# A change to a kernel

A Trainium2 kernel in raw Bass. Each change is traced through the code before it is run; then its result is given, and at the end why.

## The inputs

From the reference program:

~~~python
D_MODEL = 1024
BATCH = 1
SEQ = 512
DEPTH = 2
DEC_BATCH = 8
DEC_SEQ = 8
PAST_LEN = 1024
PAGE_SIZE = 128
N_A_LAYERS = DEPTH // 2
N_B_LAYERS = DEPTH - N_A_LAYERS
D_RNN = D_MODEL
N_LRU_BLOCKS = 8
LRU_BLOCK = D_RNN // N_LRU_BLOCKS
CONV_WIDTH = 4
LRU_C = 8.0
N_HEADS = 8
HEAD_DIM = D_MODEL // (2 * N_HEADS)
V_DIM = 2 * HEAD_DIM
D_FF = 2816
ROPE_THETA = 10000.0
Q_BLOCK = 128
NORM_EPS = 1e-6
N_ADA = 9
kernel_name = "yoco_hawk_diff_attn_macaron_adaln"
~~~

The reference program's inputs, by name, type and shape:

~~~text
x_prompt: float32 [1, 512, 1024]
x_sample: float32 [8, 8, 1024]
c_prompt: float32 [1, 1024]
c_sample: float32 [8, 1024]
state_conv: float32 [1, 8, 3, 1024]
state_h: float32 [1, 8, 1024]
cache_k: float32 [80, 128, 8, 2, 64]
cache_v: float32 [80, 128, 8, 128]
page_table: int32 [8, 8]
ada_w: float32 [2, 1024, 9216]
ada_b: float32 [2, 9216]
norm_g: float32 [2, 3, 1024]
ffn_w_gu: float32 [2, 2, 1024, 5632]
ffn_w_d: float32 [2, 2, 2816, 1024]
a_w_in: float32 [1, 1024, 2048]
a_conv_w: float32 [1, 4, 1024]
a_conv_b: float32 [1, 1024]
a_w_rg: float32 [1, 8, 128, 128]
a_b_rg: float32 [1, 1024]
a_w_ig: float32 [1, 8, 128, 128]
a_b_ig: float32 [1, 1024]
a_lambda: float32 [1, 1024]
a_w_out: float32 [1, 1024, 1024]
kv_ada_w: float32 [1024, 2048]
kv_ada_b: float32 [2048]
kv_norm_g: float32 [1024]
w_kv: float32 [1024, 2048]
b_w_q: float32 [1, 1024, 1024]
b_lambda: float32 [1, 4, 64]
b_subln_g: float32 [1, 128]
b_w_o: float32 [1, 1024, 1024]
final_g: float32 [1024]
~~~

## The kernel

This version passes the check below. Parts that the changes do not touch are left out, as marked.

~~~python
from contextlib import ExitStack
import math
import numpy as np
import concourse.bass as bass
from concourse import mybir
F32 = mybir.dt.float32
F32R = mybir.dt.float32r
I32 = mybir.dt.int32
ALU = mybir.AluOpType
ACT = mybir.ActivationFunctionType
AXX = mybir.AxisListType.X
P = 128
D_MODEL = 1024
SEQ = 512
DEC_BATCH = 8
DEC_SEQ = 8
PAST_LEN = 1024
PAGE = 128
N_HEADS = 8
HEAD_DIM = 64
# ... lines 21 to 27 left out
KT = D_MODEL // P
FT = D_FF // P
S_TOK = DEC_BATCH * DEC_SEQ
T = SEQ + S_TOK
TH = T // 2
PB = SEQ - TH
NC_ = 1 + DEC_BATCH
N_PAGES = PAST_LEN // PAGE
# ... lines 36 to 38 left out
TC = TPAD - PADS
TCH = TC // 2
S0 = SEQ + PADS
UNIT = 8 * 256
# ... lines 43 to 51 stand in the diff
N_MOD_TILES = 2 * ADA_TILES + 2 * KT
CONST = {}
_at = 0
for _name, _n in (("ident", P), ("ones", P), ("cond", KT * NC_), ("ada_b", N_MOD_TILES), ("norm_g", 6 * KT),
# ... lines 56 to 71 left out
CREDITS = {"k_out0": 16, "k_out1": 16, "v_out0": 16, "v_out1": 16, "w_done": 2, "w_lo": 2, "s0_free": 2,
           "s1_free": 2,
           "res_tmp": 1, "h_lo": 2,
           "rg_conv": NCV, "rg_scan": 2 * NSC, "rg_gate": NGA, "gates_done": 2, "rope_done": 2, "v_turned": 1,
           "v_ready": 2, "p_ready": 1, "att_ready": 2, "tp_done": 1, "attT_ready": 1, "pv_done": 8, "o_evac": 1,
           "nmx_ready": 1, "kg_done": 2, "ss_full": 1, "sp_ready": 1, "c_ready": 1, "at_done": 1,
           "at_ready": 1, "pvs_done": 1, "os_picked": 1, "os_evac": 1}
def trunk(nc, consts, xT, page_table, ada_w, w_gu, w_d8, w_d6, w_in, w_gate, w_out, w_kv, w_q, w_o, k_cache, v_cache,
          yT, conv_out, h_out, kT_out, v_prompt, v_sample):
    plan = []
    count = {"u": 0, "norm": 0, "stat": 1, "h": 0, "res": 0, "rope": 0}
    def stage(kind, units=0, **more):
        plan.append({"kind": kind, "units": units, **count, **more})
        count["u"] += units
    def norm(**more):
# ... lines 87 to 96 left out
        norm(sh=tile0 + 8 * chunk0, sc=tile0 + 8 * chunk0 + 8, g=CONST["norm_g"][0] + 8 * (3 * layer + 2 * which))
        first = 0
        for c, tiles in enumerate(CHUNKS):
            stage("up", tiles, src=w_gu[2 * layer + which], row=first)
# ... lines 101 to 106 left out
        norm(sh=tile0, sc=tile0 + 8, g=g)
# ... lines 108 to 114 left out
    stage("kv", 8, src=w_kv, row=0)
    count["rope"] += 8
    ffn(1, 0)
    mixer_norm(L1_TILE0 + 24, CONST["norm_g"][0] + 8 * 4)
    stage("q", 4, src=w_q, row=0)
    count["rope"] += 8
    stage("attention")
    count["h"] += 8
    down(src=w_o, k=8, sums=True, last=False, loaded=2, gate=(L1_TILE0 + 40, 1.0))
    ffn(1, 1)
    stage("final")
# ... lines 126 to 131 stand in the diff
        cst = sb("cst", [P, N_CONST])
        x = sb("x", [P, KT, T])
        raw = [sb(f"raw{j}", [P, UNIT]) for j in range(2)]
        w_hi = [sb("w_hi0", [P, 8, 256], F32R)]
        w_lo = [sb("w_lo0", [P, 8, 256], F32R)]
        mods = sb("mods", [P, N_MOD_TILES, NC_])
# ... lines 138 to 140 left out
        sg = [sb(f"sg{j}", [P, T]) for j in range(2)]
# ... lines 142 to 162 left out
        sums = [small[:, 168:170], small[:, 170:172]]
# ... lines 164 to 207 left out
        R = region
        hh_hi, hh_lo, h_hi, h_lo = R["hh_hi"], R["hh_lo"], R["h_hi"], R["h_lo"]
# ... lines 210 to 226 left out
        ps = ctx.enter_context(nc.psum_tensor("ps", [P, 8, 512], F32))
# ... lines 228 to 241 left out
        sems = {}
# ... lines 243 to 246 left out
        for name in ("cst_in", "x_in", "pt_in", "cond_ready", "setup_done", "setup_exp", "setup_step", "raw_full0",
                     "raw_full1", "w_hi", "out0_full", "ada_full", "pro_full", "ada_done", "ada_rows", "ada_evac",
                     "cst_late", "gate_ready", "c_zero", "os_rows", "rg_gelu", "ada_turned", "sq_full", "sq_sum",
                     "sq_last", "half_full", "res_half", "sums_full", "rstd_ready", "ln_ready", "mod_ready", "norm_t",
                     "norm_hi", "norm_lo", "norm_sv", "norm_sx", "norm_shi", "norm_s", "hh_free", "y_ready", "out_y",
                     "h_hi", "gw_full0", "gw_full1", "rope_swap", "rope_t2",
                     "kh_full0", "kh_full1", "vh_full0", "vh_full1", "sc_full", "masked",
# ... lines 254 to 259 stand in the diff
        def count(name, n):
            return n + CREDITS.get(name, 0)
        def credit(eng, *names):
# ... lines 263 to 266 left out
        def _(sp):
            credit(sp, "k_out0", "k_out1", "v_out0", "v_out1")
            sp.dma_start(cst[:, 0:LATE], consts[:, 0:LATE]).then_inc(sems["cst_in"], 16)
            sp.dma_start(x[:, :, :], xT).then_inc(sems["x_in"], 16)
# ... lines 271 to 276 stand in the diff
                for t in range(GROUP):
                    sp.dma_start(tile[:, t, :, :].rearrange("p k n -> p (k n)"), ada_w[GROUP * g + t])\
                        .then_inc(sems[full], 16)
            def unit_load(src, row, u, j):
                sp.wait_ge(sems["w_lo"], u - 1 + CREDITS["w_lo"])
                sp.dma_start(raw[j][:, 0:src.shape[-1]], src[row]).then_inc(sems[f"raw_full{j}"], 16)
                if u == 1:
                    sp.dma_start(cst[:, LATE:N_CONST], consts[:, LATE:N_CONST]).then_inc(sems["cst_late"], 16)
                    sp.dma_start(pt_sb[:, :], page_table).then_inc(sems["pt_in"], 16)
                if u in GROUP_LOADS:
# ... lines 287 to 298 left out
            def v_load(b, p):
                page = page_of(b, p, v_cache)
                if b:
                    sp.wait_ge(sems["v_used"], N_PAGES * (b - 1) + p + 1)
                sp.dma_start(vr[p][:, :], v_cache[bass.ds(page, 1)].rearrange("o p n -> p (o n)"))\
                    .then_inc(sems[f"v_full{p}"], 16)
            def head_load(h):
                j = h % 2
                if h >= 2:
                    sp.wait_ge(sems["pv_done"], 4 * (h - 1) + CREDITS["pv_done"])
                sp.dma_start(kh[j][:, :], kT_out[h, :, 0:SEQ]).then_inc(sems[f"kh_full{j}"], 16)
                sp.dma_start(vh[j][:, :, :], v_prompt[h]).then_inc(sems[f"vh_full{j}"], 16)
            for s in plan:
                u0 = s["u"]
                if s["units"]:
                    for i in range(s.get("loaded", 0) // 2, s["units"] // 2):
                        for j in range(2):
# ... lines 316 to 322 stand in the diff
                                for r in range(2):
                                    sp.wait_ge(sems[f"k_out{r}"], 16 * 4 + CREDITS[f"k_out{r}"])
                                    sp.wait_ge(sems[f"v_out{r}"], 16 * 8 + CREDITS[f"v_out{r}"])
                                sp.dma_start(ks[:, :, :], kT_out[:, :, SEQ:T].rearrange("h p s -> p h s"))\
                                    .then_inc(sems["s_small"], 16)
                                sp.dma_start(vs[:, :, :], v_sample.rearrange("h s e -> s h e"))\
                                    .then_inc(sems["s_small"], 16)
                            if s["kind"] == "rglru":
                                sp.wait_ge(sems["gates_done"], 2 * i + j - 1 + CREDITS["gates_done"])
                                sp.dma_start(gw[j], w_gate[2 * i + j]).then_inc(sems[f"gw_full{j}"], 16)
                if s["kind"] == "attention":
# ... lines 334 to 343 stand in the diff
                                k_load(n + 2, g)
                        if n == 2:
                            for j in range(2):
                                unit_load(w_o, j, u0 + j, j)
                        if n + 1 < DEC_BATCH:
                            for p in range(N_PAGES):
                                v_load(n + 1, p)
                        if n + 2 < N_HEADS:
                            head_load(n + 2)
                if s["kind"] == "kv":
                    sp.wait_ge(sems["rg_conv"], NCV * KT + CREDITS["rg_conv"])
                    sp.wait_ge(sems["rg_scan"], NSC * KT + CREDITS["rg_scan"])
# ... lines 356 to 366 left out
        def _(pe):
            credit(pe, "os_picked", "w_done", "gates_done", "v_turned", "tp_done", "pv_done", "kg_done",
                   "ss_full", "at_done", "pvs_done")
            def ada_burst(g):
                tile, full, use = (ada_pro, "pro_full", 1) if g == 1 else (ada, "ada_full", max(g, 1))
                pe.wait_ge(sems[full], 16 * GROUP * use)
                if g >= 2:
                    pe.wait_ge(sems["ada_evac"], g - 1)
                for k in range(KT):
                    for t in range(GROUP):
                        mm = pe.matmul(ps[32 * t:32 * t + 32, 4 + g % 2, 0:256], act_c[:, k, :], tile[:, t, k, :],
                                       start=(k == 0), stop=(k == KT - 1))
                mm.then_inc(sems["ada_done"], 1)
            def ada_turn(g):
                pe.wait_ge(sems["ada_rows"], g + 1)
                for t in range(2):
                    at = 256 + GROUP * NC_ * t
                    mm = pe.matmul(ps[:, 4 + g % 2, at:at + GROUP * NC_], ada_row[g % 2][:, P * t:P * t + P],
                                   c("fold"), start=True, stop=True)
                mm.then_inc(sems["ada_turned"], 1)
            def tile_products(j, half_tile, rhs_hi, rhs_lo, s, k_tiles, ready, first, done):
                for k in range(k_tiles):
                    if ready:
                        pe.wait_ge(sems[ready], first + k + 1 + CREDITS[ready])
                    whi = w_hi[j][:, k, P * half_tile:P * half_tile + P]
                    wlo = w_lo[j][:, k, P * half_tile:P * half_tile + P]
                    for n in range(2):
                        for r in (rhs_hi, rhs_lo):
                            pe.matmul(ps[:, 2 * s + n, 0:TH], whi, r[:, k, TH * n:TH * n + TH],
                                      start=(k == 0 and r is rhs_hi), stop=False)
                    for n in range(2):
# ... lines 398 to 414 stand in the diff
                    for k in range(KT):
                        pe.wait_ge(sems["norm_lo"], 16 * norm + 8 * n + k + 1)
                        end = n == 1 and k == KT - 1
                        for t in range(2):
# ... lines 419 to 432 stand in the diff
                tile_products(j, 0, h_hi, h_lo, 0, kt, None, 0, "out0_full")
                pe.wait_ge(sems["s1_free"], u + CREDITS["s1_free"])
# ... lines 435 to 445 stand in the diff
                pe.wait_ge(sems["s1_free"], u + CREDITS["s1_free"])
                for k in range(KT):
                    pe.wait_ge(sems["h_lo"], first + k + 1 + CREDITS["h_lo"])
                    for t in range(2):
                        for n in range(2):
                            mm = part(j, t, n, k, h_hi, h_lo, KT)
                        if k == KT - 1:
                            mm.then_inc(sems["w_done" if t else "out0_full"], 1)
            def products_by_half(j, first):
                for n in range(2):
                    if n == 1:
                        pe.wait_ge(sems["ss_lo"], 1)
                    for k in range(KT):
                        if n == 0:
                            pe.wait_ge(sems["h_lo"], first + k + 1 + CREDITS["h_lo"])
                        whi, wlo = w_hi[j][:, k, 0:P], w_lo[j][:, k, 0:P]
                        for w, r in ((whi, h_hi), (whi, h_lo), (wlo, h_hi)):
                            mm = pe.matmul(ps[:, n, 0:TH], w, r[:, k, TH * n:TH * n + TH],
                                           start=(k == 0 and w is whi and r is h_hi), stop=(k == KT - 1 and w is wlo))
                mm.then_inc(sems["out0_full"], 1)
            def unit(u, j, rhs_hi, rhs_lo, k_tiles, ready, first, between=None, by_half=False):
                pe.wait_ge(sems["w_lo"], u + 1 + CREDITS["w_lo"])
                pe.wait_ge(sems["s0_free"], u + CREDITS["s0_free"])
# ... lines 469 to 471 left out
                    tile_products(j, 0, rhs_hi, rhs_lo, 0, k_tiles, ready if j == 0 else None, first, "out0_full")
# ... lines 473 to 476 left out
                pe.wait_ge(sems["s1_free"], u + CREDITS["s1_free"])
                tile_products(j, 1, rhs_hi, rhs_lo, 1, k_tiles, None, 0, "w_done")
# ... lines 479 to 484 left out
            def last_sums(st, n):
                pe.wait_ge(sems["sq_last"], 2 * st + n + 1)
                pe.matmul(ps[:, 6 + n, 0:TH], ones, sg[1][:, TH * n:TH * n + TH], start=False, stop=True)\
                    .then_inc(sems["sums_full"], 1)
            def turn_v(u, m):
                pe.wait_ge(sems["s1_free"], u + 1 + CREDITS["s1_free"])
# ... lines 491 to 502 left out
            for s in plan:
                u0, norm = s["u"], s["norm"] - 1
                sums = s["stat"] - 1
                if s["kind"] == "rglru":
                    def gates(n, j, i):
                        if n == 0:
                            pe.wait_ge(sems["ada_evac"], BURSTS[u0] + 1)
# ... lines 510 to 512 left out
                        for g in range(2):
                            for q in range(2):
                                mm = pe.matmul(ps[:, 4 + 2 * g + q, 0:TCH], gw[j][:, P * g:P * g + P],
                                               xc[j][:, TCH * q:TCH * q + TCH], start=True, stop=True)
                        mm.then_inc(sems["gates_done"], 1)
                    first_unit(u0, 0, norm, sums)
                    for i in range(0, KT // 2 - 1):
                        for j in range(2):
                            unit(u0 + 2 * i + j + 1, 1 - j, hh_hi, hh_lo, KT, None, 0,
                                 between=lambda: gates(2 * i + j, j, i))
                    unit(u0 + KT - 1, 1, hh_hi, hh_lo, KT, None, 0, between=lambda: gates(KT - 2, 0, KT // 2 - 1))
                    gates(KT - 1, 1, KT // 2 - 1)
                if s["kind"] in ("up", "kv", "q"):
# ... lines 526 to 534 stand in the diff
                            pe.wait_ge(sems["s1_free"], u + CREDITS["s1_free"])
                            turn_v(u - 1, m - 1)
                            for k in range(KT):
                                for t in range(2):
                                    for n in range(2):
                                        mm = part(j, t, n, k, hh_hi, hh_lo, KT)
                                    if k == KT - 1 and t == 0:
                                        mm.then_inc(sems["out0_full"], 1)
                                mm.then_inc(sems["w_done" if k == KT - 1 else "hh_free"], 1)
                        else:
                            unit(u, j, hh_hi, hh_lo, KT, None, 0,
                                 between=(lambda: turn_v(u - 1, m - 1)) if s["kind"] == "kv" else None)
                if s["kind"] == "down":
                    h_all = s["h"]
                    for m in range(s["units"]):
                        kt = s["k"]
# ... lines 551 to 558 left out
                if s["kind"] == "attention":
                    def scores(i, j, t):
                        n = P * (i + 1)
                        pe.wait_ge(sems["p_ready"], t + CREDITS["p_ready"])
                        for m in range(2):
                            rows = slice(64 * m, 64 * m + 64)
                            mm = pe.matmul(ps[:, 4 + m, 0:n], oT[rows, t // 4, P * i:P * i + P], kh[j][rows, 0:n],
                                           start=True, stop=True)
                        mm.then_inc(sems["sc_full"], 1)
                    def turn(n, i, t, more):
# ... lines 569 to 572 left out
                        for b in range(i + 1):
                            mm = pe.transpose(ps[:, 6, P * b:P * b + P], att[:, P * b:P * b + P], ident)
# ... lines 575 to 611 left out
                    def page_outputs(b, g):
                        if g == 0:
                            pe.wait_ge(sems["at_ready"], b + 1 + CREDITS["at_ready"])
                        for p in range(4 * g, 4 * g + 4):
                            pe.wait_ge(sems[f"v_full{p}"], 16 * b + 16)
                            for q in range(4):
                                mm = pe.matmul(ps[32 * q:32 * q + 16, 2, 0:256],
# ... lines 619 to 621 left out
                        if g == 1:
                            for q in range(4):
                                at = PAST_LEN // 2 + 16 * q
                                mm = pe.matmul(ps[32 * q:32 * q + 16, 2, 0:256], aT[0:S_TOK, at:at + 16],
# ... lines 626 to 628 left out
                    def pick(b):
                        pe.wait_ge(sems["os_rows"], b + 1)
                        picks = ident.rearrange("p (q c) -> p q c", c=32)
                        for t in range(2):
                            mm = pe.matmul(ps[:, 3, 0:S_TOK].rearrange("p (q h s) -> p q h s", q=4, h=2)[:, :, t, :],
# ... lines 634 to 645 left out
                    def round_(n, j, more):
                        for i in range(4):
# ... lines 648 to 659 left out
                            if t + 1 < 4 * N_HEADS:
                                scores_ahead(t + 1)
                            turn(n, i, t, more)
# ... lines 663 to 669 stand in the diff
                        page_scores(0, g)
                    new_scores(0, 0)
                    scores_ahead(0)
# ... lines 673 to 679 left out
        def _(act):
            credit(act, "rg_gate", "p_ready", "attT_ready", "sp_ready", "at_ready")
            def split_unit(u, j):
                act.wait_ge(sems[f"raw_full{j}"], 16 * (u[0] + 1))
# ... lines 684 to 689 stand in the diff
            act.wait_ge(sems["c_zero"], 1)
            act.activation(act_c[:, :, 0:NC_], c("cond").rearrange("p (k n) -> p k n", n=NC_), ACT.Silu)\
               .then_inc(sems["cond_ready"], 1)
# ... lines 693 to 696 left out
            def ada_rows(g):
                act.wait_ge(sems["ada_done"], g + 1)
                act.activation(ada_row[g % 2], ps[:, 4 + g % 2, 0:256], ACT.Copy).then_inc(sems["ada_rows"], 1)
            def square(st, k):
                act.wait_ge(sems["sq_sum"], 8 * st + k)
                act.activation(sg[k % 2][:, :], x[:, k, :], ACT.Square).then_inc(sems["sq_full"], 1)
            def square_half(st, n):
                act.wait_ge(sems["sq_sum"], 8 * st + KT - 1)
                cols = slice(TH * n, TH * n + TH)
                act.activation(sg[1][:, cols], x[:, KT - 1, cols], ACT.Square).then_inc(sems["sq_last"], 1)
            def statistics(st, n):
                act.wait_ge(sems["sums_full"], 2 * st + n + 1)
                cols = rstd[:, TH * n:TH * n + TH]
# ... lines 710 to 713 left out
            def norm_hi(s, n, k):
                i = 8 * n + k
                cols = slice(TH * n, SEQ if n else TH)
                act.wait_ge(sems["norm_t"], 16 * s["norm"] + i + 1)
                act.activation(hh_hi[:, k, cols], ring[i % 4][:, 0:cols.stop - cols.start], ACT.Identity,
                               bias=mods[:, s["sh"] + k, 0:1]).then_inc(sems["norm_hi"], 1)
            def norm_first(s, sums, freed):
                act.wait_ge(sems["ada_evac"], s["sh"] // 8 + 1)
                for k in range(KT):
                    if freed and k < KT - 1:
                        act.wait_ge(sems["hh_free"], k + 1)
                    elif freed:
                        act.wait_ge(sems["w_done"], s["u"] + CREDITS["w_done"])
# ... lines 727 to 739 stand in the diff
            for k in range(KT - 1):
                square(0, k)
            for n in range(2):
# ... lines 743 to 746 left out
            for g in range(2):
                ada_rows(g)
            split_unit((0, 0), 0)
            for at, s in enumerate(plan):
                u0, h0 = s["u"], s["h"]
                if s["kind"] == "norm":
# ... lines 753 to 759 stand in the diff
                if s["kind"] == "up":
                    if s["rope"] == 8 and s["row"] == 0:
# ... lines 762 to 768 stand in the diff
                            act.wait_ge(sems["out0_full"], u + 1)
                            act.wait_ge(sems["s1_free"], u - 1 + CREDITS["s1_free"])
                            act.activation(halves(sg[j][:, :]), slot(0), ACT.Silu).then_inc(sems["s0_free"], 1)
                            if u in BURSTS and u not in firsts:
                                ada_rows(BURSTS[u])
                            act.wait_ge(sems["s1_free"], u + 1 + CREDITS["s1_free"])
                            act.activation(h_hi[:, 2 * i + j, :], hf[j][:, :], ACT.Copy).then_inc(sems["h_hi"], 1)
                if s["kind"] == "down":
                    if "loaded" in s:
                        act.wait_ge(sems["v_used"], N_PAGES * DEC_BATCH)
                    def squares(u, k):
                        act.wait_ge(sems["s0_free"], u + 1 + CREDITS["s0_free"])
                        square(s["stat"], k)
                        if k < KT - 2:
                            act.wait_ge(sems["s1_free"], u + 1 + CREDITS["s1_free"])
# ... lines 784 to 798 left out
                        act.wait_ge(sems["s1_free"], u0 + s["units"] + CREDITS["s1_free"])
# ... lines 800 to 805 left out
                        act.wait_ge(sems["out0_full"], u + 1)
# ... lines 807 to 810 left out
                           .then_inc(sems["s0_free"], 1)
                    def square_y(n):
                        u = u0 + n
                        act.wait_ge(sems["w_done"], u + 1 + CREDITS["w_done"])
                        act.wait_ge(sems["s1_free"], u + CREDITS["s1_free"])
# ... lines 816 to 841 left out
                        act.activation(h_hi[:, n, :], hf[j][:, :], ACT.Copy).then_inc(sems["h_hi"], 1)
# ... lines 843 to 888 left out
                                act.wait_ge(sems["w_done"], u + 1 + CREDITS["w_done"])
                                act.wait_ge(sems["v_turned"], 2 * i + j + CREDITS["v_turned"])
                                act.activation(halves(vraw[:, :]), slot(1), ACT.Copy).then_inc(sems["s1_free"], 1)
# ... lines 892 to 940 left out
                        act.activation(h_hi[:, h, 0:SEQ], oT[:, h, 0:SEQ], ACT.Copy).then_inc(sems["h_hi"], 1)
# ... lines 942 to 972 left out
        def _(dve):
# ... lines 974 to 1046 left out
            def split_unit(u, j):
                dve.wait_ge(sems["w_hi"], u + 1)
                dve.wait_ge(sems["w_done"], u - 1 + CREDITS["w_done"])
                dve.tensor_tensor(w_lo[j][:, :, :].rearrange("p k n -> p (k n)"), raw[j][:, :],
                                  w_hi[j][:, :, :].rearrange("p k n -> p (k n)").bitcast(F32),
                                  ALU.subtract).then_inc(sems["w_lo"], 1)
            def ada_bias(g):
                dve.wait_ge(sems["ada_turned"], g + 1)
                turned = ps[:, 4 + g % 2, 256:256 + 8 * NC_].rearrange("p (t q n) -> p q t n", t=2, q=GROUP)
                bias = c("ada_b")[:, 8 * g:8 * g + 8].rearrange("p (q t) -> p q t", t=2)
                dve.tensor_tensor(mods[:, 8 * g:8 * g + 8, :].rearrange("p (q t) n -> p q t n", t=2), turned,
                                  bias.unsqueeze(3).to_broadcast([P, GROUP, 2, NC_]),
                                  ALU.add).then_inc(sems["ada_evac"], 1)
# ... lines 1060 to 1066 left out
                dve.wait_ge(sems["ada_evac"], s["sc"] // 8 + 1)
# ... lines 1068 to 1072 left out
            def norm_gain(s, n, k):
                i = 8 * n + k
                cols = slice(TH * n, SEQ if n else TH)
                dve.scalar_tensor_tensor(ring[i % 4][:, 0:cols.stop - cols.start], x[:, k, cols], mod_a[:, k, 0:1],
                                         rstd[:, cols], ALU.mult, ALU.mult).then_inc(sems["norm_t"], 1)
            def norm_low(s, n, k):
                i = 8 * n + k
                cols = slice(TH * n, SEQ if n else TH)
                dve.wait_ge(sems["norm_hi"], 16 * s["norm"] + i + 1)
                dve.scalar_tensor_tensor(hh_lo[:, k, cols], ring[i % 4][:, 0:cols.stop - cols.start],
                                         mods[:, s["sh"] + k, 0:1], hh_hi[:, k, cols].bitcast(F32), ALU.add,
                                         ALU.subtract).then_inc(sems["norm_lo"], 1)
            def after_kv(s):
                return s["norm"] and plan[plan.index(s) - 1]["kind"] == "kv"
            def norm_first(s):
# ... lines 1088 to 1098 stand in the diff
                by_kb = s_mod.rearrange("p (k b c) -> p k b c", k=KT, b=DEC_BATCH)
                dve.wait_ge(sems["rstd_ready"], 2 * s["stat"])
                dve.tensor_tensor(by_k, x[:, :, SEQ:T], rstd[:, SEQ:T].unsqueeze(1).to_broadcast([P, KT, S_TOK]),
                                  ALU.mult).then_inc(sems["norm_sv"], 1)
                dve.wait_ge(sems["norm_sv"], 2 * norm + 1)
                dve.tensor_tensor(by_kb, by_kb, mod_a[:, :, 1:NC_].unsqueeze(3).to_broadcast(
                    [P, KT, DEC_BATCH, DEC_SEQ]), ALU.mult).then_inc(sems["norm_sv"], 1)
                dve.wait_ge(sems["norm_sv"], 2 * norm + 2)
                dve.tensor_tensor(by_kb, by_kb, mods[:, sh:sh + 8, 1:NC_].unsqueeze(3).to_broadcast(
                    [P, KT, DEC_BATCH, DEC_SEQ]), ALU.add).then_inc(sems["norm_sx"], 1)
                norm_gain(s, 1, 0)
                norm_gain(s, 1, 1)
                dve.wait_ge(sems["norm_sx"], norm + 1)
                dve.wait_ge(sems["norm_shi"], norm + 1)
                dve.tensor_tensor(hh_lo[:, :, SEQ:T], by_k, hh_hi[:, :, SEQ:T].bitcast(F32), ALU.subtract)\
                   .then_inc(sems["norm_s"], 1)
                norm_low(s, 1, 0)
# ... lines 1116 to 1121 stand in the diff
                add_square(0, k)
            for g in range(2):
                ada_bias(g)
            modulation(plan[0])
            split_unit(0, 0)
            def residual(u, k, t, res, half=None):
                if half:
                    dve.wait_ge(sems["half_full"], half)
                    dve.scalar_tensor_tensor(x[:, k, 0:TH], ps[:, 2 * t, 0:TH], mod_g[:, k, 0:1], x[:, k, 0:TH],
                                             ALU.mult, ALU.add).then_inc(sems["res_half"], 1)
                    dve.wait_ge(sems["w_done"], u + 1 + CREDITS["w_done"])
                else:
                    dve.wait_ge(sems["w_done" if t else "out0_full"], count("w_done" if t else "out0_full", u + 1))
# ... lines 1135 to 1138 left out
                dve.wait_ge(sems["s0_free" if t else "s1_free"], count("s0_free" if t else "s1_free", u + t))
# ... lines 1140 to 1144 left out
                   .then_inc(sems["s1_free" if t else "s0_free"], 1)
            def rope(u, t, r, scale, out, swap, a, b):
                dve.wait_ge(sems["w_done" if t else "out0_full"], count("w_done" if t else "out0_full", u + 1))
                dve.wait_ge(sems["rope_swap"], r + 1)
                dve.scalar_tensor_tensor(halves(a[:, :]), slot(t), scale, halves(c("cos")), ALU.mult, ALU.mult)\
                   .then_inc(sems["s1_free" if t else "s0_free"], 1)
# ... lines 1151 to 1160 left out
            gates_set = 0
            for at, s in enumerate(plan):
                u0, h0 = s["u"], s["h"]
# ... lines 1164 to 1170 stand in the diff
                        dve.wait_ge(sems["rstd_ready"], 2 * s["stat"] - 1 + n)
                        for k in range(KT):
# ... lines 1173 to 1179 stand in the diff
                            dve.wait_ge(sems["w_done"], u + 1 + CREDITS["w_done"])
                            dve.wait_ge(sems["s0_free"], u + 1 + CREDITS["s0_free"])
                            dve.wait_ge(sems["h_lo"], h - 1 + CREDITS["h_lo"])
                            dve.tensor_tensor(halves(hf[j][:, :]), halves(sg[j][:, :]), slot(1), ALU.mult)\
                               .then_inc(sems["s1_free"], 1)
                            if u in BURSTS:
                                ada_bias(BURSTS[u])
                if s["kind"] == "down":
                    if "loaded" in s:
                        dve.wait_ge(sems["v_used"], N_PAGES * DEC_BATCH)
                    if s["gate"]:
                        tile, half = s["gate"]
                        dve.wait_ge(sems["ada_evac"], tile // 8 + 1)
# ... lines 1193 to 1220 left out
                        dve.wait_ge(sems["s0_free"], u + 1 + CREDITS["s0_free"])
# ... lines 1222 to 1249 left out
                                                 ALU.mult).then_inc(sems["s1_free"], 1)
                        dve.wait_ge(sems["s1_free"], u + 1 + CREDITS["s1_free"])
# ... lines 1252 to 1278 left out
                        dve.wait_ge(sems["h_lo"], h0 + n - 1 + CREDITS["h_lo"])
# ... lines 1280 to 1329 left out
                if s["kind"] == "attention":
# ... lines 1331 to 1422 left out
                       .then_inc(sems["ss_n"], 1)
                    dve.wait_ge(sems["ss_hi"], 1)
                    dve.tensor_tensor(h_lo[:, :, SEQ:T], samples, h_hi[:, :, SEQ:T].bitcast(F32), ALU.subtract)\
                       .then_inc(sems["ss_lo"], 1)
# ... lines 1427 to 1444 stand in the diff
                    pool.wait_ge(sems["rope_done"], 2 * N_HEADS + CREDITS["rope_done"])
                    for b in range(0, DEC_BATCH):
                        pool.wait_ge(sems["ss_full"], b + CREDITS["ss_full"])
                        for m in range(2):
# ... lines 1449 to 1455 left out
                        pool.wait_ge(sems["h_hi"], h0 + h + 1)
                        pool.tensor_tensor(h_lo[:, h, 0:SEQ], oT[:, h, 0:SEQ], h_hi[:, h, 0:SEQ].bitcast(F32),
                                           ALU.subtract).then_inc(sems["h_lo"], 1)
def constants():
    out = {"ident": np.eye(P), "ones": np.ones((P, P)),
           "causal": np.where(np.arange(P)[None] <= np.arange(P)[:, None], 0, NEG)}
    half = HEAD_DIM // 2
# ... lines 1463 to 1467 left out
    row = np.arange(P)
# ... lines 1469 to 1476 left out
def kernel(**inputs):
# ... lines 1478 to 1483 left out
    def units(w):
        k, n = w.shape
        return np.ascontiguousarray(w.reshape(k // P, P, n // 256, 256).transpose(2, 1, 0, 3)).reshape(n // 256, P, -1)
    def paired(wa, wb):
        k, n = wa.shape
        both = np.stack([w.reshape(k // P, P, n // P, P) for w in (wa, wb)], axis=3)
# ... lines 1490 to 1547 left out
~~~

## The check

Each version is built for the chip and then run in the instruction-level simulator with its race detector on. The run must end, and the outputs must be finite and agree with the reference within bounds. A version can fail by a data race, a semaphore race, a deadlock, NaN or inf, wrong values, a read of memory that it has not written, or a refusal by the build. The simulator fills memory that was never written with NaN and refuses most reads of bytes that still belong to an earlier tile.

## Change 1, to the kernel above

~~~diff
--- before.py
+++ after.py
@@ -43,9 +43,10 @@
 CHUNKS = (8, 8, 6)
 STRIP_ORDER = (0, 2, 4, 6, 1, 3, 5, 7)
 GROUP = 4
-BURST_UNITS = (3, 8, 13, 18, 23, 34, 46, 55, 61, 67, 73, 80, 88, 95, 100, 104, 109, 122)
+BURST_UNITS = (3, 8, 13, 18, 23, 34, 46, 55, 61, 67, 73, 80, 88, 95, 100, 104, 122, 130)
 BURSTS = {u: g + 2 for g, u in enumerate(BURST_UNITS)}
-GROUP_LOADS = {(1 if g == 2 else 46 if g == 8 else BURST_UNITS[g - 3] + 4): g for g in range(2, 20)}
+GROUP_LOADS = {(1 if g == 2 else 46 if g == 8 else 128 if g == 19 else BURST_UNITS[g - 3] + 4): g
+               for g in range(2, 20)}
 ADA_TILES = N_ADA * KT
 KV_TILE0 = ADA_TILES
 L1_TILE0 = ADA_TILES + 2 * KT
@@ -126,6 +127,8 @@
     assert N_MOD_TILES == 8 * (2 + len(BURSTS))
     u_out = next(s["u"] + s["units"] for s in plan if s["kind"] == "rglru")
     firsts = {s["u"] for s in plan if s["kind"] == "norm"}
+    pairs = {u: i for i, u in enumerate(s["u"] for s in plan if s["kind"] == "up" and s["row"] == 0)}
+    h_out_o = next(s["h"] for s in plan if "loaded" in s)
     with ExitStack() as ctx:
         def sb(name, shape, dt=F32, where=None):
             return (where or ctx).enter_context(nc.sbuf_tensor(name, shape, dt))
@@ -254,6 +257,7 @@
                      "coef_ready", "att_part", "s_small", "k_full0", "k_full1", *[f"v_full{i}" for i in range(N_PAGES)],
                      "qbd_zero", "qbd_ready", "smasked", "smax", "snmx", "srs", "so_sq", "so_ln", "so_sum",
                      "so_rs", "so_n", "ss_sq", "ss_sum", "ss_ln", "ss_rs", "ss_n", "ss_hi", "ss_lo", "v_used",
+                     "pair_full", "pair_gate", "pair_prod", "pair_hi",
                      "state_out",
                      "rg_pad", *CREDITS):
             sem(name)
@@ -271,6 +275,9 @@
             def group_load(g):
                 if g == 8:
                     sp.wait_ge(sems["rg_scan"], NSC * KT + CREDITS["rg_scan"])
+                if g == 19:
+                    sp.wait_ge(sems["ss_lo"], 1)
+                    sp.wait_ge(sems["h_lo"], h_out_o + CREDITS["h_lo"])
                 if g >= 2:
                     sp.wait_ge(sems["ada_done"], 1 if g == 2 else g)
                 tile, full = (ada_pro, "pro_full") if g == 1 else (ada, "ada_full")
@@ -316,7 +323,7 @@
                             unit_load(s["src"], s["row"] + 2 * i + j, u0 + 2 * i + j, j)
                             if s["kind"] == "q" and (i, j) == (1, 0):
                                 sp.wait_ge(sems["pt_in"], 16)
-                                sp.wait_ge(sems["ada_done"], N_MOD_TILES // 8)
+                                sp.wait_ge(sems["ada_done"], N_MOD_TILES // 8 - 1)
                                 sp.wait_ge(sems["w_done"], u0 + CREDITS["w_done"])
                                 for g in range(2):
                                     k_load(0, g)
@@ -334,10 +341,12 @@
                     sp.wait_ge(sems["w_done"], u0 + CREDITS["w_done"])
                     for h in range(2):
                         head_load(h)
-                    for p in range(N_PAGES):
+                    for p in range(4):
                         v_load(0, p)
                     for g in range(2):
                         k_load(1, g)
+                    for p in range(4, N_PAGES):
+                        v_load(0, p)
                     for n in range(DEC_BATCH):
                         if n + 2 < DEC_BATCH:
                             for g in range(2):
@@ -398,17 +407,19 @@
                         mm = pe.matmul(ps[:, 2 * s + n, 0:TH], wlo, rhs_hi[:, k, TH * n:TH * n + TH],
                                        start=False, stop=(k == k_tiles - 1))
                 mm.then_inc(sems[done], 1)
-            def part(j, t, n, k, rhs_hi, rhs_lo, k_tiles):
+            def part(j, t, n, k, rhs_hi, rhs_lo, k_tiles, bank=None):
                 cols = slice(TH * n, TH * n + TH)
                 whi, wlo = w_hi[j][:, k, P * t:P * t + P], w_lo[j][:, k, P * t:P * t + P]
-                out = ps[:, 2 * t + n, 0:TH]
+                out = ps[:, 2 * t + (n if bank is None else bank), 0:TH]
                 pe.matmul(out, whi, rhs_hi[:, k, cols], start=(k == 0), stop=False)
                 pe.matmul(out, whi, rhs_lo[:, k, cols], start=False, stop=False)
                 return pe.matmul(out, wlo, rhs_hi[:, k, cols], start=False, stop=(k == k_tiles - 1))
-            def first_unit(u, j, norm, sums, between=None):
+            def first_unit(u, j, norm, sums):
                 pe.wait_ge(sems["w_lo"], u + 1 + CREDITS["w_lo"])
                 pe.wait_ge(sems["s0_free"], u + CREDITS["s0_free"])
                 pe.wait_ge(sems["s1_free"], u + CREDITS["s1_free"])
+                ada_burst(BURSTS[u])
+                last_sums(sums, 1)
                 for n in range(2):
                     if n == 1:
                         pe.wait_ge(sems["norm_s"], norm + 1)
@@ -419,14 +430,36 @@
                             mm = part(j, t, n, k, hh_hi, hh_lo, KT)
                             if end:
                                 mm.then_inc(sems["w_done" if t else "out0_full"], 1)
-                        if (n, k) == (0, 1) and sums:
-                            last_sums(sums, 1)
-                        if (n, k) == (0, 3) and between:
-                            between()
+                ada_turn(BURSTS[u])
+            def first_pair(u, norm, sums, between=None):
+                pe.wait_ge(sems["w_lo"], u + 1 + CREDITS["w_lo"])
+                pe.wait_ge(sems["s0_free"], u + CREDITS["s0_free"])
+                pe.wait_ge(sems["s1_free"], u + CREDITS["s1_free"])
+                if u in BURSTS:
+                    ada_burst(BURSTS[u])
+                if sums:
+                    last_sums(sums, 1)
+                for n in range(2):
+                    for m in range(2):
+                        if n == 0 and m == 1:
+                            pe.wait_ge(sems["w_lo"], u + 2 + CREDITS["w_lo"])
+                        if n == 1:
+                            pe.wait_ge(sems["pair_prod"], 2 * pairs[u] + m + 1)
+                        if n == 1 and m == 0:
+                            pe.wait_ge(sems["norm_s"], norm + 1)
+                        for k in range(KT):
+                            if m == 0:
+                                pe.wait_ge(sems["norm_lo"], 16 * norm + 8 * n + k + 1)
+                            for t in range(2):
+                                mm = part(m, t, n, k, hh_hi, hh_lo, KT, bank=m)
+                                if k == KT - 1 and n == 1:
+                                    mm.then_inc(sems["w_done" if t else "out0_full"], 1)
+                            if (n, m, k) == (0, 0, 3) and between:
+                                between()
+                        if n == 0:
+                            mm.then_inc(sems["pair_full"], 1)
                     if n == 0 and u in BURSTS:
-                        ada_burst(BURSTS[u])
-                if u in BURSTS:
-                    ada_turn(BURSTS[u])
+                        ada_turn(BURSTS[u])
             def unit_with_sums(u, j, kt, st):
                 pe.wait_ge(sems["w_lo"], u + 1 + CREDITS["w_lo"])
                 pe.wait_ge(sems["s0_free"], u + CREDITS["s0_free"])
@@ -435,11 +468,10 @@
                 for n in range(2):
                     for k in range(kt):
                         mm = part(j, 1, n, k, h_hi, h_lo, kt)
-                        if n == 1 and k == 1:
+                        if n == 1 and k == kt - 2:
                             acc_sums(st)
-                        if n == 1 and k == kt - 3:
-                            last_sums(st, 0)
                     mm.then_inc(sems["w_done" if n else "half_full"], 1)
+                last_sums(st, 0)
             def unit_by_k(u, j, first):
                 pe.wait_ge(sems["w_lo"], u + 1 + CREDITS["w_lo"])
                 pe.wait_ge(sems["s0_free"], u + CREDITS["s0_free"])
@@ -526,9 +558,13 @@
                     after_kv = s["kind"] == "up" and s["rope"] == N_HEADS and s["row"] == 0
                     for m in range(s["units"]):
                         u, j = u0 + m, m % 2
-                        if u in firsts:
-                            first_unit(u, j, norm, 0 if after_kv else sums,
+                        if u in pairs:
+                            first_pair(u, norm, 0 if after_kv else sums,
                                        between=(lambda: turn_v(u0 - 1, KT - 1)) if after_kv else None)
+                        elif u - 1 in pairs:
+                            continue
+                        elif u in firsts:
+                            first_unit(u, j, norm, sums)
                         elif s["kind"] == "kv" and m == KT - 1:
                             pe.wait_ge(sems["w_lo"], u + 1 + CREDITS["w_lo"])
                             pe.wait_ge(sems["s0_free"], u + CREDITS["s0_free"])
@@ -663,7 +699,7 @@
                             weigh(n, i, j, t)
                         pick(n)
                     pe.wait_ge(sems["w_done"], u0 + CREDITS["w_done"])
-                    pe.wait_ge(sems["ada_evac"], N_MOD_TILES // 8)
+                    pe.wait_ge(sems["ada_evac"], N_MOD_TILES // 8 - 1)
                     pe.wait_ge(sems["rope_done"], 2 * N_HEADS + CREDITS["rope_done"])
                     pe.wait_ge(sems["s_small"], 32)
                     for g in range(2):
@@ -684,6 +720,15 @@
                 act.wait_ge(sems["w_done"], u[1] - 1 + CREDITS["w_done"])
                 act.activation(w_hi[j][:, :, :].rearrange("p k n -> p (k n)"), raw[j][:, :], ACT.Copy)\
                    .then_inc(sems["w_hi"], 1)
+            def split_half(u, j, half):
+                if half == 0:
+                    act.wait_ge(sems[f"raw_full{j}"], 16 * (u // 2 + 1))
+                    act.wait_ge(sems["w_done"], u - 1 + CREDITS["w_done"])
+                part = slice(4 * half, 4 * half + 4)
+                cols = slice(4 * 256 * half, 4 * 256 * half + 4 * 256)
+                done = act.activation(w_hi[j][:, part, :].rearrange("p k n -> p (k n)"), raw[j][:, cols], ACT.Copy)
+                if half == 1:
+                    done.then_inc(sems["w_hi"], 1)
             def look_ahead(u0, i, j):
                 split_unit((u0 // 2 + i + j, u0 + 2 * i + j + 1), 1 - j)
             act.wait_ge(sems["cst_in"], 16)
@@ -727,13 +772,29 @@
                     norm_hi(s, 0, k)
                     if k == 3 and sums:
                         statistics(sums, 1)
+                    if s["u"] in pairs and not freed and k in (4, 6):
+                        split_half(s["u"] + 1, 1, (k - 4) // 2)
+            def pair_gate(u, m, n):
+                if n == 0:
+                    act.wait_ge(sems["pair_full"], 2 * pairs[u] + m + 1)
+                else:
+                    act.wait_ge(sems["out0_full"], u + m + 1)
+                act.activation(sg[1 - n][:, TH * m:TH * m + TH], ps[:, m, 0:TH], ACT.Silu)\
+                   .then_inc(sems["s0_free" if n else "pair_gate"], 1)
+            def pair_hi(u, m, n):
+                if n == 0:
+                    act.wait_ge(sems["pair_prod"], 2 * pairs[u] + m + 1)
+                else:
+                    act.wait_ge(sems["s1_free"], u + m + 1 + CREDITS["s1_free"])
+                act.activation(h_hi[:, m, TH * n:TH * n + TH], sg[1 - n][:, TH * m:TH * m + TH], ACT.Copy)\
+                   .then_inc(sems["h_hi" if n else "pair_hi"], 1)
             def norm_second(s):
                 act.wait_ge(sems["norm_sx"], s["norm"] + 1)
                 act.activation(hh_hi[:, :, SEQ:T], s_mod.rearrange("p (k c) -> p k c", k=KT), ACT.Copy)\
                    .then_inc(sems["norm_shi"], 1)
                 for k in range(KT):
                     norm_hi(s, 1, k)
-                    if k == 3 and s["u"] in BURSTS:
+                    if k == 3 and s["u"] in BURSTS and s["u"] not in pairs:
                         ada_rows(BURSTS[s["u"]])
             act.wait_ge(sems["x_in"], 16)
             act.wait_ge(sems["sq_sum"], 1)
@@ -753,7 +814,15 @@
                     after_kv = at and plan[at - 1]["kind"] == "kv"
                     if not after_kv:
                         norm_first(s, s["stat"] - 1, False)
+                    elif u0 in pairs:
+                        split_unit((u0 // 2, u0 + 1), 1)
+                    if u0 in pairs:
+                        if u0 in BURSTS:
+                            ada_rows(BURSTS[u0])
+                        pair_gate(u0, 0, 0)
                     norm_second(s)
+                    if u0 in pairs:
+                        pair_gate(u0, 1, 0)
                     if after_kv:
                         act.wait_ge(sems["v_ready"], KT + CREDITS["v_ready"])
                         store_v(KT - 1)
@@ -762,7 +831,16 @@
                         for j in range(2):
                             act.wait_ge(sems[f"k_out{j}"], 16 * 4 + CREDITS[f"k_out{j}"])
                             act.wait_ge(sems[f"v_out{j}"], 32 * 4 + CREDITS[f"v_out{j}"])
-                    for i in range(0, s["units"] // 2):
+                    if u0 in pairs:
+                        for m in range(2):
+                            pair_hi(u0, m, 0)
+                        pair_gate(u0, 0, 1)
+                        look_ahead(u0, 0, 1)
+                        pair_hi(u0, 0, 1)
+                        pair_gate(u0, 1, 1)
+                        pair_hi(u0, 1, 1)
+                        act.wait_ge(sems["h_lo"], h0 + 2 + CREDITS["h_lo"])
+                    for i in range(1 if u0 in pairs else 0, s["units"] // 2):
                         for j in range(2):
                             u, h = u0 + 2 * i + j, h0 + 2 * i + j
                             look_ahead(u0, i, j)
@@ -1088,11 +1166,24 @@
                 dve.wait_ge(sems["h_lo"], s["h"] + CREDITS["h_lo"])
                 dve.wait_ge(sems["s1_free"], s["u"] - (1 if after_kv(s) else 0) + CREDITS["s1_free"])
                 dve.wait_ge(sems["rstd_ready"], 2 * s["stat"] - 1)
-                norm_gain(s, 0, 0)
-                for k in range(1, KT):
+                for k in range(2):
                     norm_gain(s, 0, k)
-                    norm_low(s, 0, k - 1)
-                norm_low(s, 0, KT - 1)
+                for k in range(2, KT):
+                    if k >= 4:
+                        dve.wait_ge(sems["norm_lo"], 16 * s["norm"] + k - 3)
+                    norm_gain(s, 0, k)
+                    norm_low(s, 0, k - 2)
+                for k in range(KT - 2, KT):
+                    norm_low(s, 0, k)
+            def pair_prod(u, m, n):
+                if n == 0:
+                    dve.wait_ge(sems["pair_gate"], 2 * pairs[u] + m + 1)
+                else:
+                    dve.wait_ge(sems["w_done"], u + m + 1 + CREDITS["w_done"])
+                    dve.wait_ge(sems["s0_free"], u + m + 1 + CREDITS["s0_free"])
+                both = sg[1 - n][:, TH * m:TH * m + TH]
+                dve.tensor_tensor(both, both, ps[:, 2 + m, 0:TH], ALU.mult)\
+                   .then_inc(sems["s1_free" if n else "pair_prod"], 1)
             def norm_second(s):
                 norm, sh = s["norm"], s["sh"]
                 by_k = s_mod.rearrange("p (k c) -> p k c", k=KT)
@@ -1116,6 +1207,8 @@
                 for k in range(2, KT):
                     norm_gain(s, 1, k)
                     norm_low(s, 1, k - 1)
+                    if k == 3 and s["u"] in pairs:
+                        pair_prod(s["u"], 0, 0)
                 norm_low(s, 1, KT - 1)
             clear_sums()
             for k in range(KT - 1):
@@ -1164,7 +1257,13 @@
                 if s["kind"] == "norm":
                     if not after_kv(s):
                         norm_first(s)
+                    if u0 in pairs:
+                        split_unit(u0 + 1, 1)
                     norm_second(s)
+                    if u0 in pairs:
+                        if u0 in BURSTS:
+                            ada_bias(BURSTS[u0])
+                        pair_prod(u0, 1, 0)
                 if s["kind"] == "final":
                     for n in range(2):
                         cols = slice(TH * n, TH * n + TH)
@@ -1173,7 +1272,11 @@
                             dve.scalar_tensor_tensor(y[:, k, cols], x[:, k, cols], c("final_g")[:, k:k + 1],
                                                      rstd[:, cols], ALU.mult, ALU.mult).then_inc(sems["y_ready"], 1)
                 if s["kind"] == "up":
-                    for i in range(0, s["units"] // 2):
+                    if u0 in pairs:
+                        pair_prod(u0, 0, 1)
+                        split_unit(u0 + 2, 0)
+                        pair_prod(u0, 1, 1)
+                    for i in range(1 if u0 in pairs else 0, s["units"] // 2):
                         for j in range(2):
                             u, h = u0 + 2 * i + j, h0 + 2 * i + j
                             split_unit(u + 1, 1 - j)
@@ -1427,18 +1530,32 @@
         @block.gpsimd
         def _(pool):
             credit(pool, "h_lo")
+            def pair_lo(u, h, m, n):
+                if n == 0:
+                    pool.wait_ge(sems["pair_hi"], 2 * pairs[u] + m + 1)
+                else:
+                    pool.wait_ge(sems["h_hi"], count("h_hi", h + m + 1))
+                cols = slice(TH * n, TH * n + TH)
+                low = pool.tensor_tensor(h_lo[:, m, cols], sg[1 - n][:, TH * m:TH * m + TH],
+                                         h_hi[:, m, cols].bitcast(F32), ALU.subtract)
+                if n == 1:
+                    low.then_inc(sems["h_lo"], 1)
             def lo_part(tile, k, hi, lo, hi_sem, n, lo_sem):
                 pool.wait_ge(sems[hi_sem], count(hi_sem, n + 1))
                 pool.tensor_tensor(lo[:, k, :], tile[:, :], hi[:, k, :].bitcast(F32), ALU.subtract)\
                     .then_inc(sems[lo_sem], 1)
             for s in plan:
                 h0 = s["h"]
+                if s["u"] in pairs and s["kind"] == "up":
+                    for n in range(2):
+                        for m in range(2):
+                            pair_lo(s["u"], h0, m, n)
                 if s["kind"] in ("up", "rglru"):
-                    for i in range(0, s["units"] // 2):
+                    for i in range(1 if s["u"] in pairs else 0, s["units"] // 2):
                         for j in range(2):
                             lo_part(hf[j], 2 * i + j, h_hi, h_lo, "h_hi", h0 + 2 * i + j, "h_lo")
                 if s["kind"] == "q":
-                    pool.wait_ge(sems["ada_done"], N_MOD_TILES // 8)
+                    pool.wait_ge(sems["ada_done"], N_MOD_TILES // 8 - 1)
                     pool.memset(qbd[:, :], 0.0).then_inc(sems["qbd_zero"], 1)
                 if s["kind"] == "attention":
                     pool.wait_ge(sems["qbd_zero"], 1)
~~~

### Trace

1. Hunks in order.
- BURST_UNITS: groups 18 and 19 move to units 122 and 130; GROUP_LOADS puts group 19 at unit 128.
- `pairs`, `h_out_o`; four new semaphores.
- `group_load`: group 19 waits on `ss_lo` and `h_lo`.
- SP: `ada_done` limit 20 becomes 19; `v_load(0,4..7)` moves behind `k_load(1,g)`.
- PE: `part` gains `bank`; `first_unit` bursts early; new `first_pair` on banks 0-3; `unit_with_sums` moves the bank 6/7 sums; dispatch; `ada_evac` limit 19.
- ACT: `split_half`, `pair_gate`, `pair_hi`; the `up` loop starts at 1 for pairs.
- DVE: `norm_first` runs two tiles behind on `ring`; `pair_prod`; early `split_unit`; `ada_bias`.
- Pool: `pair_lo`; the `qbd` memset limit becomes 19.

2. Unit numbers. An ffn has 22 up units and 3 × 4 down units, 34 in all. So norms stand at u = 0, 34 (rglru), 46, 80 (kv), 88, 122 (q), 130. `pairs` = {0:0, 46:1, 88:2, 130:3}. `first_unit` now indexes `BURSTS[u]` without a test. Its callers are 34, 80 and 122, which hold groups 7, 13 and 18, so there is no KeyError. N_MOD_TILES = 144 + 16 = 160 = 8·(2+18), so the assert holds.

3. Are modulation groups late? ffn(1,1) has sh = 88+48 = 136 (group 17), sc = 144 (group 18), gate 152 (group 19). Group 17 bursts at 104, 18 at 122, both before norm 130. Group 19 bursts at 130, before the down that waits `ada_evac` ≥ 20. The q norm uses groups 14 and 15, and w_o's gate 128 is group 16 at u = 100. All arrive earlier.

4. Loads. The keys are 1,7,12,17,22,27,46,50,59,65,71,77,84,92,99,104,108,128, all distinct. Group 18 loads at 108, needing `ada_done` ≥ 18, met by group 17 at 104. The k_load wait is `ada_done` ≥ 19, which group 18's burst at 122 gives. With the old limit 20 it would hang, so each printed limit had to move, and each does. PE's `ada_evac` ≥ 19 matches.

5. Does the group 19 load overwrite attention buffers? Unit 128 is loaded in the down stage (`loaded=2`). The load waits `ss_lo` ≥ 1 and `h_lo` ≥ h_out_o + 2, so every prompt head and the sample tail have been split. No cycle: neither event needs unit 128's weights. Whether `act_c` or `qbd` shares bytes is in omitted lines; the printed code does not settle it.

6. Pair banks. n=0: m=0 writes banks 0 and 2, m=1 writes 1 and 3 (`2 * t + bank`). n=1 rewrites them after `pair_prod` ≥ 2·pair + m + 1. `pair_prod(m,0)` reads bank 2+m and itself waits for `pair_gate`, which reads bank m. So both readers finished. Final values: `out0_full`, `w_done`, `s0_free` and `s1_free` each rise twice per pair, once per unit, as u0+2 expects.

7. Deadlock in the pair? PE m=1 needs `w_lo` of u0+1. ACT supplies `w_hi` by `split_half` at k = 4 and 6 (or `split_unit` after kv), and DVE issues `split_unit(u0 + 1, 1)` before `norm_second`. For u0 = 46: `w_done` ≥ 46+2 means units through 45. SP's load of 47 waits `w_lo` ≥ 46+2, satisfied by unit 45's split. ACT's `pair_gate(0,0)` needs n=0, m=0 only, hence `norm_lo` 8 of the first half, issued by `norm_first`. DVE reaches `pair_prod(0,0)` after k=3, with its gate already queued on ACT before `norm_second`. `ada_bias` waits for `ada_turned`, issued after n=0 m=1, which needs no `pair_prod`. PE n=1 then needs `pair_prod`, whose gate follows ACT's `norm_second`. No cycle.

8. `sg` reuse. n=0 products sit in sg[1], m in columns 0:288 and 288:576; n=1 in sg[0]. Width T = 576 fits. sg[1] was last read by `last_sums`: PE issues `last_sums(sums, 1)` before the products, and matmuls complete in order by the Trainium skill's tensor engine page, so `pair_full` covers it. Pool reads both; ACT waits `h_lo` ≥ h0+2+2 before the next silu. Only `pair_lo` at n=1 increments, but each Pool core does its n=0 share first, so the count covers both halves.

9. Full tiles: `h_hi`/`h_lo` of tile m get columns 0:288 at n=0 and 288:576 at n=1; the increments come in the order m=0, 1. Down's wait first+k+1+2 is met only with both halves written. Pool operands are SBUF only; DVE's product has a single PSUM input.

10. Ring. `norm_gain(k)` writes slot k%4, last read by `norm_low(k-4)`. At k=4 the wait is `norm_lo` ≥ base+1, at k=7 base+4: exactly low 0 and low 3. Low k waits for `norm_hi`, so ACT's read is over too. At the switch to n=1, gain 8 follows the `norm_sv` waits, which come behind low 7. Closed.

11. Bursts early. At u=46 group 8 goes to bank 4, waiting `ada_evac` ≥ 7, so group 6 has left that bank. Its load follows unit 46's and waits `rg_scan`, already reachable. For pairs ACT calls `ada_rows` before the gate, and `norm_second` skips pairs: once each. DVE calls `ada_bias` once, since the `up` loop starts at unit u0+2.

12. `unit_with_sums`: `last_sums(st, 0)` now follows `w_done`. It needs `sq_last`, which comes from half 0's residual after `half_full`; nothing in that chain needs a later PE instruction. For kt = 6, `acc_sums` falls at k=4, once.

13. After kv (u=88): the burst (group 14, bank 4) now precedes `turn_v(87)`; before, it followed. Which bank `turn_v` writes is omitted. Likewise `pair_gate` writes sg before the `k_out`/`v_out` waits, while h_hi is still written behind them. Where the kv staging lies is omitted; no printed line puts it in sg.

14. `k_load(1,g)` ahead of four V loads: page scores need no V. The waits inside `k_load` are omitted; no printed wait makes a cycle.

15. Weighing. The printed counters, banks and halves all close. The riskiest new access is the n=1 overwrite of banks 0-3, closed by `pe.wait_ge(sems["pair_prod"], 2 * pairs[u] + m + 1)`. What remains is unseen aliasing around u=88 and `act_c`; were it bad, a race would likely come first. The forecast is a pass.

Verdict before the run: it passes the check (chance of passing: 66 in 100).

### Result

The version passed the check. It also gave the right result on a Trainium2 chip.

## Why change 1 passed

A near version failed with a data race:

~~~text
RaceCondition: Single-core race (core 0)
WRITE(h_hi) without proper synchronization with prior op READ(rk1) that updates s_k_out1 to 80, but this WRITE only waited on s_k_out1 >= 64. The prior op is SDMA packets on HWDGE queue of Activation (qActDynamicHW) engines 0,1,2,3,4,5,6,7,8,9,10,11,12,13,14,15 (#19 on engine 0).
Prior Instruction I-21801 : ACT DMACopy wait:S[s_rope_done]>=10 out=[dt.float32@out_kT_out_set+516096:[[576, 128], [1, 576]]] in=[dt.float32@rk1_set:[[576, 128], [1, 576]]] queue=qActDynamicHW mode=Copy oob_is_err=True cce_op=AluOpType.bypass single_packet=False ant_dge_precooked=True  update:S[s_k_out1]+=16
[cut]
~~~

From that version to this one:

~~~diff
--- before.py
+++ after.py
@@ -824,6 +824,4 @@
                     if u0 in pairs:
                         pair_gate(u0, 1, 0)
-                        for m in range(2):
-                            pair_hi(u0, m, 0)
                     if after_kv:
                         act.wait_ge(sems["v_ready"], KT + CREDITS["v_ready"])
@@ -835,4 +833,6 @@
                             act.wait_ge(sems[f"v_out{j}"], 32 * 4 + CREDITS[f"v_out{j}"])
                     if u0 in pairs:
+                        for m in range(2):
+                            pair_hi(u0, m, 0)
                         pair_gate(u0, 0, 1)
                         look_ahead(u0, 0, 1)
~~~

`rk1` holds rotated keys that ACT's queue copies out, and `h_hi` evidently shares its bytes; the lines placing both are left out. Moving gate work into the norm stage could have taken the first `h_hi` writes ahead of those copies at u0 = 88, right after kv.

In this version `pair_gate(u0, 0, 0)` and `pair_gate(u0, 1, 0)` run early, but they write `sg`. `pair_hi(u0, m, 0)`, the first write of `h_hi`, stands in the `up` branch, behind `act.wait_ge(sems[f"k_out{j}"], 16 * 4 + CREDITS[f"k_out{j}"])`. That is 64 + 16 = 80, the credit included.

The near version called `pair_hi` in the norm branch, ahead of that wait. The message names the result: `WRITE(h_hi)` waited only for `s_k_out1 >= 64`, while the DMA reading `rk1` raises it to 80. That DMA writes at offset 516096 = 7 · 128 · 576, head 7, the fourth store on `k_out1`.

The rule comes from the message and the DMA page: a DMA's read of its source is known to be over at its full semaphore count, not at a lower one, so bytes may be rewritten behind a wait for it. The version passed the check and gave the right result on the chip.

The trace in hindsight. The forecast was right. Step 13 came nearest: it saw `h_hi` "still written behind" the `k_out`/`v_out` waits, but did not know that `rk1` shares those bytes, and step 15 ranked the rewrite of banks 0-3 as riskier. That order of gate, wait and `pair_hi` is what the near version broke.

Step 7 is false in "PE n=1 then needs `pair_prod`, whose gate follows ACT's `norm_second`": for m = 0 the gate `pair_gate(u0, 0, 0)` precedes `norm_second`; only m = 1's follows it. No cycle arises either way.

Steps 5, 13 and 14 rest on left-out lines. The pass settles their doubts on `act_c`, the kv staging and `k_load` for the simulator, and the chip's result agreed.

To carry over. When work moves ahead of a stage boundary in a kernel with shared SBUF regions, list the waits it passes and check each moved write's buffer against the DMAs those waits guard, with credits added to the counts.
